# A change to a kernel

A Trainium2 kernel in raw Bass. Each change is traced through the code before it is run; then its result is given, and at the end why.

## The inputs

From the reference program:

~~~python
D_MODEL = 1024
BATCH = 1
SEQ = 1024
DEPTH = 2
DEC_BATCH = 8
DEC_SEQ = 4
PAST_LEN = 2048
PAGE_SIZE = 128
N_EVEN = (DEPTH + 1) // 2
N_ODD = DEPTH // 2
W_CONV = D_MODEL // 2
CONV_WIDTH = 31
N_HEADS = 8
HEAD_DIM = 64
KV_HEADS = 2
GROUP = N_HEADS // KV_HEADS
W_ATTN = N_HEADS * HEAD_DIM
KV_W = 2 * KV_HEADS * HEAD_DIM
CMP_STRIDE = 16
CMP_BLOCK = 2 * CMP_STRIDE
SEL_BLOCK = 64
N_SEL = 16
WINDOW = 512
Q_BLOCK = 128
W_POOL = D_MODEL
POOL_WINDOWS = (2, 4, 8, 16)
N_POOL_GROUPS = 4
POOL_GROUP_W = W_POOL // N_POOL_GROUPS
POOL_MAX = 16
LN_EPS = 1e-5
NEG_INF = -1e30
SEL_FORCE = 1e9
DEEPNORM_ALPHA = (2 * DEPTH) ** 0.25
DEEPNORM_BETA = (8 * DEPTH) ** -0.25
EVEN_SPLITS = (W_CONV, W_CONV, W_CONV, W_ATTN, KV_W, KV_W, KV_W, 3 * N_HEADS, W_ATTN)
E_IN = 3 * W_CONV + 2 * W_ATTN + 3 * KV_W + 3 * N_HEADS
kernel_name = 'hybrid_conv_nsa_pool_decoder_step'
~~~

The reference program's inputs, by name, type and shape:

~~~text
x_prompt: float32 [1, 1024, 1024]
x_sample: float32 [8, 4, 1024]
cache_kv_cmp: float32 [1, 160, 128, 2, 2, 64]
cache_kv_sel: float32 [1, 160, 128, 2, 2, 64]
state_win_kv: float32 [1, 8, 512, 2, 2, 64]
state_conv: float32 [1, 8, 30, 512]
state_pool: float32 [1, 8, 15, 1024]
page_table: int32 [8, 16]
w_in_even: float32 [1, 1024, 3352]
w_cmp: float32 [1, 32, 2, 2, 64]
conv_w: float32 [1, 31, 512]
conv_b: float32 [1, 512]
conv_ln_g: float32 [1, 512]
conv_ln_b: float32 [1, 512]
w_out_even: float32 [1, 1024, 1024]
w_in_odd: float32 [1, 1024, 2048]
w_pool_grp: float32 [1, 4, 256, 256]
pool_scale: float32 [1, 1024]
w_out_odd: float32 [1, 1024, 1024]
ln_g: float32 [2, 1024]
ln_b: float32 [2, 1024]
~~~

## The kernel

This version passes the check below. Parts that the changes do not touch are left out, as marked.

~~~python
from contextlib import ExitStack
import numpy as np
import concourse.bass as bass
from concourse import mybir
F32 = mybir.dt.float32
F32R = mybir.dt.float32r
BF16 = mybir.dt.bfloat16
I32 = mybir.dt.int32
ALU = mybir.AluOpType
ACT = mybir.ActivationFunctionType
AX = mybir.AxisListType.X
P = 128
D = 1024
SEQ = 1024
DB, DS = 8, 4
NSAMP = DB * DS
T = SEQ + NSAMP
CH = T // 3
KT = D // P
NTT = SEQ // P + 1
WC = 512
CW = 31
HD = 64
GROUP = 4
PAST, PAGE = 2048, 128
NPG = PAST // PAGE
CSTR = 16
NCP = SEQ // CSTR - 1
NCS = (PAST + DS) // CSTR - 1
SELB = 64
NBLK = PAST // SELB
NFREE = NBLK - 2
NPICK = 16 - 3
WIN = 512
PMAX = 16
ALPHA = 4.0 ** 0.25
EPS = 1e-5
NEG = -1e30
SCALE = HD ** -0.5
O_VAL, O_GLU, O_AG, O_Q, O_KV, O_G, O_BG = 0, 512, 1024, 1536, 2048, 2816, 2840
E_IN = 3352
UW = CW - 1 + SEQ
US = CW - 1 + DS
VW = PMAX - 1 + SEQ
VS = PMAX - 1 + DS
NM = 26
M_KV, M_Q, M_AG, M_BG = 8, 14, 18, 22
LOW_DVE = (13, 25)
def tok(tt):
    return slice(tt * P, min(tt * P + P, T))
def ntok(tt):
    return min(P, T - tt * P)
def program(nc, x_prompt, x_sample, cache_kv_cmp, cache_kv_sel, state_win_kv, state_conv, state_pool, page_table,
# ... lines 54 to 57 left out
    with ctx:
        ctx.enter_context(nc.allow_non_contiguous_dma("small rows and relayouts"))
        base = (nc.sbuf_base + 31) // 32 * 32
        arena = ctx.enter_context(nc.sbuf_tensor("arena", [P, (206016 + 6368) // 4], F32))
        def at(name, shape, dt, off):
            return nc.alloc_sbuf_tensor_at(name, shape, dt, offset=base + off)
        def sems(*names):
            return [ctx.enter_context(nc.semaphore(n)) for n in names]
        dram = lambda name, shape, dt=F32: nc.dram_tensor(name, shape, dt, kind="Internal").ap()
# ... lines 67 to 69 left out
        PS = ctx.enter_context(nc.psum_tensor("PS", [P, 8, 512], F32))
        XH = at("XH", [P, KT, T], F32R, 0)
        XL = at("XL", [P, KT, T], F32R, 33792)
        XHf, XLf = XH[:].bitcast(F32), XL[:].bitcast(F32)
        Q = at("Q", [P, 4, T], F32, 67584)
        BG = at("BG", [P, 4, T], F32, 84480)
        KV = at("KV", [P, 6, T], F32, 101376)
        U = at("U", [P, 4, UW + DB * US], F32, 126720)
        AG = [at(f"AG{i}", [P, T], F32, o) for i, o in enumerate((126720, 132032, 193632, 197856))]
        Y = at("Y", [P, 4, T], F32, 147936)
        WRAW = at("WRAW", [P, 2, KT, P], F32, 164832)
        WH = at("WH", [P, 2, KT, P], F32R, 173024)
        WL = at("WL", [P, 2, KT, P], F32R, 181216)
        SIG = at("SIG", [P, T], F32, 189408)
        CTMP = at("CTMP", [P, 8, 256], F32, 193632)
        AB = at("AB", [P, 2, 2, 256], F32, 201824)
        WB = at("WB", [P, 32, 256], F32, 67584)
        XC = at("XC", [P, 2, 2048], F32, 147936)
        XIN = at("XIN", [P, 3, D], F32, 101376)
        ROWS = at("ROWS", [34, 512], F32, 101376 + 12288)
        WCR = at("WCR", [32, 256], F32, 101376 + 14336)
        PSR = at("PSR", [8, P], F32, 101376 + 15360)
        STC = at("STC", [120, 2, 512], F32, 101376 + 15872)
        cur = [206528]
        def const(name, shape, dt=F32):
            n = int(np.prod(shape[1:])) * (2 if dt == BF16 else 4)
            t = at(name, shape, dt, cur[0])
            cur[0] += (n + 31) // 32 * 32
            return t
# ... lines 99 to 101 left out
        SM = const("SM", [P, 208])
        ULAST_AT = cur[0]
        ULAST = const("ULAST", [P, 4, 62])
        idxf = const("idxf", [P, 40])
        idx = const("idx", [P, 32], I32)
        GTOK_AT = cur[0]
        GTOK = const("GTOK", [P, NTT, 24])
        KCT = const("KCT", [P, 2, 64])
        STAT = const("STAT", [P, 48])
        EPSC = const("EPSC", [P, 1])
        assert cur[0] <= 206016 + 6368, cur[0]
        VC = at("VC", [64, P], F32, ULAST_AT)
        CWT = SM[:, 0:136].rearrange("p (i k) -> p i k", i=4)
        WCT = SM[:, 136:200].rearrange("p (x j) -> p x j", x=2)
        PSC = SM[:, 200:208]
# ... lines 117 to 128 left out
        (s_dve, s_pool, s_out, s_gd) = sems("s_dve", "s_pool", "s_out", "s_gd")
# ... lines 130 to 135 left out
        UROW = at("UROW", [32, 2, 512], F32, 189408)
        G = at("G", [24, T], F32, 202304)
        SMP = at("SMP", [P, 2, DS, DB], F32, GTOK_AT)
        NSQ = 7
        SQ = at("SQ", [P, NSQ, CH], F32, 136256)
        RSTD = at("RSTD", [P, CH], F32, 136256 + NSQ * CH * 4)
        LN_BANK = ((6, 7, 6), (7, 6, 7))
        TM = at("TM", [P, NTT, 768], F32, 164832)
        def x_rows(tt):
            return xp_rows[tok(tt), :] if tt < NTT - 1 else xs_rows
# ... lines 146 to 165 left out
        def flat(banks):
            return banks.rearrange("p a c -> p (a c)")
        def samples(tile_cols):
            return tile_cols.rearrange("p (b t) -> p b t", b=DB)
# ... lines 170 to 221 left out
        def load_w(sp, m):
            at_col = 0
            for c, n in mm_cols(m):
                sp.dma_start(WRAW[:, m % 2, :, at_col:at_col + n], w_in[:, :, c:c + n]).then_inc(s_raw[m % 2], 16)
                at_col += n
        def low(eng, m):
            n = 24 if m == NM else P
            eng.wait_ge(s_wh, m + 1)
            eng.tensor_tensor(WL[:, m % 2, :, 0:n], WRAW[:, m % 2, :, 0:n], WH[:, m % 2, :, 0:n].bitcast(F32),
                              ALU.subtract).then_inc(s_wl, 1)
        def pool_program(po):
            k = [0]
            def link(ins):
                k[0] += 1
                ins.then_inc(s_pool, 1)
                po.wait_ge(s_pool, k[0])
# ... lines 238 to 247 left out
            def gather(n):
                b, hf = n // 2, n % 2
                if n >= 2:
                    po.wait_ge(s_xcfree, n - 1)
                o = 8 + 8 * hf + b
                po.indirect_dma_start(out=XC[:, n % 2, :], out_offset=None, in_=cmp_halves,
                                      in_offset=bass.IndirectOffsetOnAxis(ap=idx[:, o:o + 1], axis=0))\
                    .then_inc(s_xc[n % 2], 16)
# ... lines 256 to 281 left out
            def high(m):
                act.wait_ge(s_raw[m % 2], raw_need[m])
                if m >= 2:
                    act.wait_ge(s_mm, m - 1)
                n = 24 if m == NM else P
                act.activation(WH[:, m % 2, :, 0:n], WRAW[:, m % 2, :, 0:n], ACT.Copy).then_inc(s_wh, 1)
# ... lines 288 to 324 left out
            def square(n):
                c, i = n // 4, n % 4
                act.wait_ge(s_yc, c + 1)
                if n >= NSQ:
                    act.wait_ge(s_sqr, n - NSQ + 1)
                act.activation(SQ[:, n % NSQ, :], Y[:, i, c * CH:c * CH + CH], ACT.Square).then_inc(s_sq, 1)
            def deviation(c):
                act.wait_ge(s_sqr, 4 * c + 4)
                if c:
                    act.wait_ge(s_yn, 4 * c)
                act.activation(RSTD[:, :], PS[:, LN_BANK[1][c], 0:CH], ACT.Sqrt, bias=EPSC[:, :]).then_inc(s_stdc, 1)
# ... lines 336 to 367 left out
            def link(ins):
                k[0] += 1
                ins.then_inc(s_dve, 1)
                v.wait_ge(s_dve, k[0])
# ... lines 372 to 398 left out
            def glu(i):
                v.wait_ge(s_ev, 2 + 2 * i + 2)
                v.tensor_tensor(U[:, i, CW - 1:UW], U[:, i, CW - 1:UW], SIG[:, 0:SEQ], ALU.mult)
                us = samples(U[:, i, UW:])[:, :, CW - 1:US]
                link(v.tensor_tensor(us, us, SIG[:, SEQ:T].rearrange("p (b t) -> p b t", b=DB), ALU.mult))
                v.tensor_copy(ULAST[:, i, 0:CW - 1], U[:, i, SEQ:UW])
                v.tensor_copy(ULAST[:, i, CW - 1:].rearrange("p (b t) -> p b t", b=DB), us).then_inc(s_u, 1)
# ... lines 406 to 528 left out
            def product(slot, mcols):
                b0 = 3 * slot
                for kk in range(KT):
                    for n, (w, x) in enumerate(((WH, XH), (WH, XL), (WL, XH))):
                        for c in range(3):
                            ins = pe.matmul(PS[0:mcols, b0 + c, 0:CH], w[:, slot, kk, 0:mcols], x[:, kk, c * CH:(c + 1) * CH],
                                            start=(kk == 0 and n == 0), stop=(kk == KT - 1 and n == 2))
                return ins
            def mean(c):
                if c == 2:
                    pe.wait_ge(s_yc, 1)
                for i in range(4):
                    ins = pe.matmul(PS[:, LN_BANK[0][c], 0:CH], meanm[:, :], Y[:, i, c * CH:(c + 1) * CH], start=(i == 0),
                                    stop=(i == 3))
                ins.then_inc(s_mean, 1)
            def variance(c):
                if c == 0:
                    pe.wait_ge(s_yc, 2)
                elif c == 1:
                    pe.wait_ge(s_yc, 3)
                else:
                    pe.wait_ge(s_stdc, 1)
                for i in range(4):
                    pe.wait_ge(s_sq, 4 * c + i + 1)
                    pe.matmul(PS[:, LN_BANK[1][c], 0:CH], meanm[:, :], SQ[:, (4 * c + i) % NSQ, :], start=(i == 0),
                              stop=(i == 3)).then_inc(s_sqr, 1)
            def one(m):
                pe.wait_ge(s_wl, m + 1)
                pe.wait_ge(s_ev, m + 1)
                product(m % 2, 24 if m == NM else P).then_inc(s_mm, 1)
# ... lines 559 to 599 left out
        PRS = at("PRS", [P, GROUP, SEQ], F32, 16896)
        PRW = at("PRW", [P, GROUP, WIN + P], F32, 50688)
        PRC = at("PRC", [P, GROUP, 64], F32, 60928)
        PT = at("PT", [P, 2, 512], F32, 61952)
        MASKC = at("MASKC", [P, SEQ], BF16, 200800)
        MASKW = at("MASKW", [P, WIN + P], BF16, 202848)
        NMX, DEN, RCP = (STAT[:, 12 * i:12 * i + 12] for i in range(3))
        CMPB, SELBR, WINB = 0, 1, 2
        UNITS = [(qt, gp, br) for qt in range(SEQ // P) for gp in range(2) for br in (SELBR, WINB, CMPB)]
        NP = 2 * len(UNITS)
        NO = 2 * (SEQ // P)
        QBD = at("QBD", [P, DB, 32], F32, 122496)
        SE = at("SE", [P, 64], F32, 124320)
        GR = SE[:, 0:6].rearrange("p (a c) -> p a c", a=2)
        TCOL = SE[:, 6:7]
# ... lines 615 to 617 left out
        EMX, ENM, EDN, ERC = (SE[:, 27 + 4 * i:31 + 4 * i] for i in range(4))
        TI = at("TI", [P, 8], I32, 124320 + 256)
        NEWM = at("NEWM", [P, 2, NSAMP], F32, 124608)
        PTN = at("PTN", [NSAMP, 2, 64], F32, 124864)
        LOW = at("LOW", [P, 8], F32, 125376)
        GSM = at("GSM", [P, P], F32, 125408)
        KCA = at("KCA", [P, DB, 256], F32, 101376)
        KCB = [at("KCB0", [P, 4, 256], F32, 192480), at("KCB1", [P, 4, 256], F32, 196576)]
        KCTS = at("KCTS", [P, 4, 2, P], F32, 159488)
        LT = at("LT", [P, NFREE, NFREE], F32, 114048)
        RG = at("RG", [P, NFREE, NFREE], F32, 192480)
        RE = at("RE", [P, NFREE, NFREE], F32, 196096)
        RING = at("RING", [P, 2, 4096], F32, 126720)
        KTS = at("KTS", [P, 2, 512], F32, 114048)
        SS = at("SS", [P, PAST + NSAMP], F32, 192480)
        SW = at("SW", [P, WIN + NSAMP], F32, 204128)
        PTS = at("PTS", [P, 16, 64], F32, 159488)
        PTW = at("PTW", [P, 4, 64], F32, 163584)
        M128, PC, PTC, OS = (TM[:, 2 * i:2 * i + 2, 512:640] for i in range(4))
        M32, CNT, SCR = (TM[:, 2 * i:2 * i + 2, 256:288] for i in range(3))
        def window(b):
            return TM[:, 4 * (b % 2):4 * (b % 2) + 4, 0:256]
        (s_qbd, s_kab, s_gr, s_wc0, s_wc1, s_kc, s_cnm, s_cex, s_pcn, s_pcg, s_rank, s_snm, s_eex, s_ern, s_esc, s_pvb, s_lt,
         s_gsm2, s_xf, s_xe) = sems(
            "s_qbd", "s_kab", "s_gr", "s_wc0", "s_wc1", "s_kc", "s_cnm", "s_cex", "s_pcn", "s_pcg", "s_rank", "s_snm", "s_eex",
            "s_ern", "s_esc", "s_pvb", "s_lt", "s_gsm2", "s_xf", "s_xe")
        s_wc = [s_wc0, s_wc1]
        s_ring = sems("s_ring0", "s_ring1")
        def key_tiles(u):
            qt, _, br = UNITS[u]
            return {SELBR: list(range(qt + 1)), WINB: list(range(max(0, qt - 4), qt + 1)), CMPB: [0]}[br]
        def nkeys(u):
            return NCP if UNITS[u][2] == CMPB else P * len(key_tiles(u))
        def banks_each(u):
            return -(-nkeys(u) // 512)
        def probs(u, x, k0, n):
            return {SELBR: PRS, WINB: PRW, CMPB: PRC}[UNITS[u][2]][:, x, k0:k0 + n]
        def mask_of(u):
            qt, _, br = UNITS[u]
            n = nkeys(u)
            if br == CMPB:
                return mask_cmp[:, 56 - 8 * qt:56 - 8 * qt + NCP]
            if br == WINB and qt >= 4:
                return MASKW[:, :]
            return MASKC[:, SEQ - n:SEQ]
        PV_PARTS = 4
        SAMPLE = [(("kca",), 12000, 0)]
        for a in range(2):
            SAMPLE += [(("kct", a), 2500, 600), (("take", ("kct", a)), 700, 0)]
        SAMPLE += [(("csc",), 1300, 1600), (("cmax",), 900, 0), (("cexp",), 1200, 0), (("cnorm",), 1200, 0),
                   (("gs",), 1300, 600), (("take", ("gs",)), 700, 0),
                   (("pct",), 1500, 300), (("take", ("pct",)), 500, 0)]
        SAMPLE += [(("rank", a, n), 2500, 0) for a in range(2) for n in range(3)]
        for gi in range(4):
            for i in range(5):
                for b in (2 * gi, 2 * gi + 1):
                    first = i == 0 and b == 2 * gi
                    SAMPLE += [(("kt", b, i), (24000 if gi else 2500) if first else 1300, 600), (("take", ("kt", b, i)), 700, 0)]
                SAMPLE += [(("sc", gi, i), 1300, 700), (("take", ("sc", gi, i)), 700, 0)]
            SAMPLE += [(("new", gi), 1300, 500), (("take", ("new", gi)), 500, 0),
                       (("low", gi), 900, 0), (("sexp", gi), 800, 0), (("srec", gi), 3000, 0), (("sscale", gi), 400, 0)]
            for i in range(3):
                SAMPLE += [(("pt", gi, i), 1300 if i else 4000, 700), (("take", ("pt", gi, i)), 700, 0)]
            SAMPLE += [(("pv", gi, k), 0 if k else 1300, 1600) for k in range(PV_PARTS)]
            if gi < 3:
                SAMPLE.append((("gather", gi + 1), 0, 0))
            SAMPLE.append((("take", ("pv", gi, PV_PARTS - 1)), 700, 0))
            if gi % 2:
                SAMPLE += [(("ot", gi // 2), 1300, 300), (("take", ("ot", gi // 2)), 500, 0)]
        BANK7 = [x[1] for x, _, _ in SAMPLE if x[0] == "take"]
        BANK7.insert(2, ("csc",))
        filled = {x: n + 1 for n, x in enumerate(BANK7)}
        def emptied(x):
            if x == ("csc",):
                return s_cex, 2
            return s_xe, filled[x] - (filled[x] > filled[("csc",)])
        ORDER = []
        turn_unit, unit_last_turn, scores_end = [], {}, {}
        todo = [(u, i) for u in range(len(UNITS)) for i in range(len(key_tiles(u)))]
        at_ns, pair, since, later, to_exp, to_rcp, scaled = 0, 0, 0, [], [], [], -1
        nxt_sample, sample_at = 0, SAMPLE[0][1]
        LAG = 5000
        while pair < NP or todo or nxt_sample < len(SAMPLE):
            if pair == NP and not todo:
                at_ns = max(at_ns, sample_at)
            while nxt_sample < len(SAMPLE) and sample_at <= at_ns:
                x, _, cost = SAMPLE[nxt_sample]
                ORDER.append(x)
                at_ns += cost
                nxt_sample += 1
                if nxt_sample < len(SAMPLE):
                    sample_at = at_ns + SAMPLE[nxt_sample][1]
            if pair == NP and not todo:
                ORDER += later
                later = []
                continue
            u, i = todo[0] if todo else (len(UNITS), 0)
# ... lines 715 to 717 left out
            if ready and (since < 2 or not slot_free):
                ORDER.append(("T", len(turn_unit), u, i))
                turn_unit.append(u)
                unit_last_turn[u] = len(turn_unit) - 1
                todo.pop(0)
# ... lines 723 to 725 left out
            else:
                ORDER.append(("S", pair))
                at_ns += nkeys(pair // 2) * 2 + 150
                if pair % 2:
                    scores_end[pair // 2] = at_ns
                to_exp = [pair]
                pair += 1
                since = 0
                turned_branch = False
            ORDER += [("E", p) for p in exp_now] + [("C", p) for p in rcp_now]
            scaled = max([scaled] + rcp_now)
            if pair == NP and to_exp:
                ORDER += [("C", p) for p in to_rcp] + [("E", NP - 1), ("C", NP - 1)]
                scaled, to_exp, to_rcp = NP - 1, [], []
            ORDER += later
            later = [("O", u // 3)] if turned_branch else []
            if pair == NP and not todo:
                ORDER.append(("F",))
        NB = 4
        row_bank, row_waits, holder, nxt = [], [], {}, 0
        for j in range(2 * NP):
            n = banks_each(j // 4)
            nxt = (nxt + n - 1) // n * n % NB
            row_waits.append(max(holder.get(nxt + i, -1) for i in range(n)))
            row_bank.append(nxt)
            for i in range(n):
                holder[nxt + i] = j
            nxt = (nxt + n) % NB
        def scores_of(p, h):
            u, b0 = p // 2, row_bank[2 * p + h]
            return flat(PS[:, b0:b0 + banks_each(u), :])[:, 0:nkeys(u)]
        def stat(p, h):
            return 2 * (p % 6) + h
        def evac_count(t):
            return (s_pted, t // 2 + 1) if t % 2 == 0 else (s_ptea, t // 2 + 1)
        def rows_of(b):
            return slice(32 * (b % 4), 32 * (b % 4) + 32)
        def grp_rows(gi):
            return slice(64 * (gi % 2), 64 * (gi % 2) + 64)
        def pe_attention(pe):
            pending = [None]
            def values(t, u, i):
                qt, gp, br = UNITS[u]
                pe.wait_ge(*evac_count(t))
                first = br == SELBR and i == 0
                n = 2 * qt + gp
                if first and n:
                    pe.wait_ge(s_om, n)
                kt = key_tiles(u)[i]
                for h in range(2):
                    hb = HD * h
                    v, rows = {SELBR: (TM[:, kt, 384 + hb:384 + hb + HD], P), WINB: (TM[:, kt, 640 + hb:640 + hb + HD], P),
                               CMPB: (VC[0:NCP, hb:hb + HD], NCP)}[br]
                    ins = pe.matmul(PS[hb:hb + HD, 6, 256 * gp:256 * gp + 256], v, PT[0:rows, t % 2, 256 * h:256 * h + 256],
                                    start=first, stop=(br == CMPB))
                ins.then_inc(s_pv, 1)
            def flush():
                if pending[0]:
                    values(*pending[0])
                pending[0] = None
            def bank7_free(x):
                if filled[x] > 1:
                    pe.wait_ge(*emptied(BANK7[filled[x] - 2]))
            def sample(x):
                if x[0] == "kct":
                    bank7_free(x)
                    pe.wait_ge(s_kc, x[1] + 1)
                    for j in range(4):
                        ins = pe.transpose(PS[:, 7, j * P:j * P + NCS], KCA[0:NCS, 4 * x[1] + j, 0:P], ident[0:NCS, 0:NCS])
                    ins.then_inc(s_xf, 1)
                elif x[0] == "csc":
                    bank7_free(x)
                    pe.wait_ge(s_qbd, 1)
                    for b in range(DB):
                        ins = pe.matmul(PS[rows_of(b), 7, b // 4 * P:b // 4 * P + NCS], QBD[:, b, :], KCTS[:, b % 4, b // 4, 0:NCS],
                                        start=True, stop=True)
                    ins.then_inc(s_xf, 1)
                elif x[0] == "gs":
                    bank7_free(x)
                    pe.wait_ge(s_gsm2, 1)
# ... lines 806 to 808 left out
                    ins.then_inc(s_xf, 1)
                elif x[0] == "pct":
                    bank7_free(x)
                    pe.wait_ge(s_pcg, 2)
                    for a in range(2):
                        ins = pe.transpose(PS[:, 7, a * P:a * P + P], PC[:, a, :], ident[:, :])
                    ins.then_inc(s_xf, 1)
                elif x[0] == "kt":
                    _, b, i = x
                    bank7_free(x)
# ... lines 819 to 825 left out
                    ins.then_inc(s_xf, 1)
                elif x[0] == "sc":
                    bank7_free(x)
                    for b in (2 * x[1], 2 * x[1] + 1):
                        ins = pe.matmul(PS[rows_of(b), 7, :], QBD[:, b, :], KTS[:, b % 2, :], start=True, stop=True)
                    ins.then_inc(s_xf, 1)
                elif x[0] == "new":
                    bank7_free(x)
                    for n, keys in enumerate((KV[:, 2, SEQ:T], KV[:, 4, SEQ:T])):
                        for b in (2 * x[1], 2 * x[1] + 1):
                            ins = pe.matmul(PS[rows_of(b), 7, n * NSAMP:n * NSAMP + NSAMP], QBD[:, b, :], keys, start=True, stop=True)
                    ins.then_inc(s_xf, 1)
                elif x[0] == "pt":
                    _, gi, i = x
                    r = grp_rows(gi)
# ... lines 841 to 850 left out
                    ins.then_inc(s_xf, 1)
                elif x[0] == "pv":
                    _, gi, part = x
                    if part == 0:
                        bank7_free(("pv", gi, PV_PARTS - 1))
                    terms = []
                    for n in range(23):
                        for b in (2 * gi, 2 * gi + 1):
# ... lines 859 to 866 left out
                            else:
                                p, w = PTC[0:NCS, b // 4, rows_of(b)], KCA[0:NCS, b, P:256]
                            terms.append((n, b, p, w))
                    for n, b, p, w in terms[12 * part:12 * part + 12]:
                        ins = pe.matmul(PS[rows_of(b), 7, 0:P], p, w, start=(n == 0), stop=(n == 22))
                    if part == PV_PARTS - 1:
                        ins.then_inc(s_pvb, 1)
                elif x[0] == "ot":
                    bank7_free(x)
                    pe.transpose(PS[:, 7, 0:P], OS[:, x[1], :], ident[:, :]).then_inc(s_xf, 1)
            pe.wait_ge(s_stdc, 3)
            pe.wait_ge(s_gtok, 1)
            pe.wait_ge(s_tm, NTT)
            for ev in ORDER:
                if ev[0] == "S":
                    p = ev[1]
# ... lines 883 to 915 left out
        def evacuate_turn(eng, copy, t, u, sem):
            eng.wait_ge(s_tpt, t + 1)
            if t >= 2:
                eng.wait_ge(s_pv, t - 1)
            rows = NCP if UNITS[u][2] == CMPB else P
            copy(PT[0:rows, t % 2, :], PS[0:rows, 4 + t % 2, :]).then_inc(sem, 1)
        def act_attention(act):
            copy = lambda o, i: act.activation(o, i, ACT.Copy)
            act.wait_ge(s_al, 4)
            def exponential(p):
                u = p // 2
                if u >= 3:
                    act.wait_ge(s_tpt, unit_last_turn[u - 3] + 1)
                for h in range(2):
                    c = stat(p, h)
                    act.wait_ge(s_nm, 2 * p + h + 1)
                    act.activation(probs(u, 2 * (p % 2) + h, 0, nkeys(u)), scores_of(p, h), ACT.Exp, bias=NMX[:, c:c + 1],
                                   scale=-1.0, accum_out=DEN[:, c:c + 1]).then_inc(s_exp, 1)
            def sample(x):
                if x[0] == "cexp":
                    act.wait_ge(s_stored, 1)
                    for a in range(2):
                        act.wait_ge(s_cnm, a + 1)
                        act.activation(PC[:, a, 0:NCS], PS[:, 7, a * P:a * P + NCS], ACT.Exp, bias=ENM[:, a:a + 1], scale=SCALE,
                                       accum_out=EDN[:, a:a + 1]).then_inc(s_cex, 1)
                elif x[0] == "sexp":
                    gi = x[1]
                    r = grp_rows(gi)
                    act.wait_ge(s_snm, gi + 1)
                    for i, t in enumerate((SS, SW)):
                        act.activation(t[r, :], t[r, :], ACT.Exp, bias=ENM[r, 2 + i:3 + i], scale=-1.0,
                                       accum_out=EDN[r, 2 + i:3 + i]).then_inc(s_eex, 1)
                elif x[0] == "take" and x[1][0] in ("kct", "pct", "kt", "pt"):
                    x = x[1]
                    act.wait_ge(s_xf, filled[x] - len([y for y in BANK7[:filled[x]] if y[0] == "pv"]))
                    if x[0] == "kct":
                        ins = copy(KCTS[:, :, x[1], 0:NCS], PS[:, 7, :].rearrange("p (b n) -> p b n", b=4)[:, :, 0:NCS])
                    elif x[0] == "pct":
                        ins = copy(PTC[:, :, :], PS[:, 7, 0:2 * P].rearrange("p (a r) -> p a r", a=2))
                    elif x[0] == "kt":
                        act.wait_ge(s_rank, 2)
                        ins = copy(KTS[:, x[1] % 2, :], PS[:, 7, :])
                    elif x[2] < 2:
                        ins = copy(PTS[:, 8 * x[2]:8 * x[2] + 8, :], PS[:, 7, :].rearrange("p (j r) -> p j r", j=8))
                    else:
                        copy(PTW[:, :, :], PS[:, 7, 0:256].rearrange("p (j r) -> p j r", j=4))
                        ins = copy(PTN[:, :, :], PS[0:NSAMP, 7, 256:384].rearrange("p (j r) -> p j r", j=2))
                    ins.then_inc(s_xe, 1)
            for ev in ORDER:
                if ev[0] == "E":
                    exponential(ev[1])
# ... lines 967 to 971 left out
        def dve_attention(v, link):
            def recip(p):
                c = stat(p, 0)
                d = DEN[:, c:c + 2]
                v.wait_ge(s_exp, 2 * p + 2)
                if UNITS[p // 2][2] == CMPB:
                    link(v.tensor_scalar(d, d, 1e-30, None, ALU.max))
                v.reciprocal(RCP[:, c:c + 2], d).then_inc(s_rc, 1)
            def lowest(out, in0, mask, acc):
                return v.tensor_tensor_reduce(out=out, in0=in0, in1=mask, scale=-SCALE, scalar=1e27, op0=ALU.add, op1=ALU.min,
                                              accum_out=acc)
            def sample(x):
                if x[0] == "kca":
                    v.wait_ge(s_kab, 16 * 5)
                    for a in range(2):
                        k = KCA[0:NCS, 4 * a:4 * a + 4, :]
                        v.tensor_tensor(k, k, KCB[a][0:NCS, :, :], ALU.add).then_inc(s_kc, 1)
                    v.wait_ge(s_kc, 2)
                elif x[0] == "cmax":
                    v.wait_ge(s_stored, 1)
                    v.memset(PC[:, :, NCS:P], 0.0)
                    v.wait_ge(s_xf, filled[("csc",)])
                    for a in range(2):
                        link(v.tensor_reduce(EMX[:, a:a + 1], PS[:, 7, a * P:a * P + NCS], AX, ALU.max))
                        v.tensor_scalar(ENM[:, a:a + 1], EMX[:, a:a + 1], -SCALE, None, ALU.mult).then_inc(s_cnm, 1)
                elif x[0] == "cnorm":
                    for a in range(2):
                        v.wait_ge(s_cex, a + 1)
                        link(v.reciprocal(ERC[:, a:a + 1], EDN[:, a:a + 1]))
                        v.tensor_scalar(PC[:, a, 0:NCS], PC[:, a, 0:NCS], ERC[:, a:a + 1], None, ALU.mult).then_inc(s_pcn, 1)
                elif x == ("take", ("gs",)):
                    v.wait_ge(s_gr, 32)
                    link(v.memset(M32[:, :, :], 0.0))
                    v.wait_ge(s_xf, filled[("gs",)])
                    for a in range(2):
                        ins = v.tensor_reduce(SCR[:, a, :], PS[:, 7, a * P:a * P + P].rearrange("p (k e) -> p k e", e=4)[:, :, 0:3],
                                              AX, ALU.add)
                    ins.then_inc(s_xe, 1)
                    for a in range(2):
                        v.tensor_scalar(PC[:, a, :], PC[:, a, :], GR[:, a, 0:1], None, ALU.mult).then_inc(s_pcg, 1)
                    v.wait_ge(s_pcg, 2)
                elif x[0] == "rank":
                    _, a, n = x
                    me = SCR[:, a, 1:1 + NFREE].unsqueeze(2).to_broadcast([P, NFREE, NFREE])
# ... lines 1016 to 1023 left out
                    else:
                        link(v.tensor_reduce(CNT[:, a, 0:NFREE], RG[:, :, :], AX, ALU.add))
                        link(v.tensor_scalar(M32[:, a, 1:1 + NFREE], CNT[:, a, 0:NFREE], NPICK - 0.5, NEG, ALU.is_gt, ALU.mult))
                        v.tensor_copy(M128[:, a, :].rearrange("p (k e) -> p k e", e=4),
                                      M32[:, a, :].unsqueeze(2).to_broadcast([P, NBLK, 4])).then_inc(s_rank, 1)
                        v.wait_ge(s_rank, a + 1)
                elif x[0] == "low":
                    gi = x[1]
                    r = grp_rows(gi)
                    v.wait_ge(*emptied(("new", gi)))
                    v.tensor_reduce(ENM[r, 2:3], LOW[r, 0:5], AX, ALU.min)
                    v.tensor_reduce(ENM[r, 3:4], LOW[r, 5:7], AX, ALU.min).then_inc(s_snm, 1)
                elif x[0] == "srec":
                    r = grp_rows(x[1])
                    v.wait_ge(s_eex, 2 * x[1] + 2)
                    v.reciprocal(ERC[r, 2:4], EDN[r, 2:4]).then_inc(s_ern, 1)
                elif x[0] == "take" and x[1][0] in ("sc", "new", "pv", "ot"):
                    x = x[1]
                    gi = x[1]
                    r, a = grp_rows(gi), gi // 2
                    if x[0] == "pv":
                        v.wait_ge(s_pvb, gi + 1)
                        v.tensor_copy(OS[r, a, :], PS[r, 7, 0:P]).then_inc(s_xe, 1)
                        return
                    v.wait_ge(s_xf, filled[x] - len([y for y in BANK7[:filled[x]] if y[0] == "pv"]))
                    if x[0] == "sc" and x[2] < 4:
                        i = x[2]
                        lowest(SS[r, i * 512:i * 512 + 512].rearrange("p (j n) -> p j n", j=4),
                               PS[r, 7, :].rearrange("p (j n) -> p j n", j=4),
                               M128[r, a, :].unsqueeze(1).to_broadcast([64, 4, P]), LOW[r, i:i + 1]).then_inc(s_xe, 1)
                    elif x[0] == "sc":
                        oldest = PS[r, 7, :].rearrange("p (k n) -> p k n", k=4)[:, :, 0]
                        link(v.tensor_tensor(oldest, oldest, WM4[r, :], ALU.add))
                        lowest(SW[r, 0:WIN], PS[r, 7, :], MASKC[r, 0:WIN], LOW[r, 5:6]).then_inc(s_xe, 1)
                    elif x[0] == "new":
                        lowest(SS[r, PAST:], PS[r, 7, 0:NSAMP], NEWM[r, a, :], LOW[r, 4:5])
                        lowest(SW[r, WIN:], PS[r, 7, NSAMP:2 * NSAMP], NEWM[r, a, :], LOW[r, 6:7]).then_inc(s_xe, 1)
# ... lines 1061 to 1068 left out
            v.wait_ge(s_masks, 1)
            for ev in ORDER:
                if ev[0] == "S":
                    p = ev[1]
# ... lines 1073 to 1093 left out
        def pool_attention(po, link):
            def gather(b):
                po.indirect_dma_start(out=RING[:, b % 2, :], out_offset=None, in_=sel_chunks,
                                      in_offset=bass.IndirectOffsetOnAxis(ap=idx[:, 24 + b:25 + b], axis=0))\
                    .then_inc(s_ring[b % 2], 16)
# ... lines 1099 to 1112 left out
            scaled_pairs = 0
            for ev in ORDER:
                if ev[0] == "C":
                    scaled_pairs += 1
# ... lines 1117 to 1120 left out
                    for h in range(2):
                        c = (GROUP * h + 2 * gp + p % 2) * 3 + br
                        x = probs(u, 2 * (p % 2) + h, 0, nkeys(u))
                        po.tensor_scalar(x, x, RCP[:, stat(p, h):stat(p, h) + 1], GTOK[:, qt, c:c + 1], ALU.mult, ALU.mult)\
                            .then_inc(s_scl, 1)
                elif ev[0] == "sscale":
                    gi = ev[1]
                    r, a = grp_rows(gi), gi // 2
# ... lines 1129 to 1152 left out
        def dve_sample_early(v, link):
# ... lines 1154 to 1165 left out
            new = NEWM[:, :, :].rearrange("p a (b t) -> p (a b) t", t=DS)
            v.tensor_tensor(new, new, NM4.unsqueeze(1).to_broadcast([P, 2 * DB, DS]), ALU.add).then_inc(s_qbd, 1)
            v.wait_ge(s_qbd, 1)
        (s_iota,) = sems("s_iota")
# ... lines 1170 to 1189 left out
        def act_join(act):
            act.wait_ge(s_sc, 2 * NP)
            act_out_weights(act, 0, range(4))
            act.wait_ge(s_done_attn, 1)
            for tt in range(NTT):
                act.activation(XH[:, 4:8, tok(tt)], BG[:, :, tok(tt)], ACT.Copy).then_inc(s_oh, 1)
            act.wait_ge(s_ol, NTT)
            act_out_weights(act, 0, range(4, KT))
        def dve_join(v):
            def low(tt):
                v.wait_ge(s_oh, tt + 1)
                v.tensor_tensor(XL[:, 4:8, tok(tt)], BG[:, :, tok(tt)], XHf[:, 4:8, tok(tt)], ALU.subtract).then_inc(s_ol, 1)
            dve_out_weight(v, 1)
            low(0)
            dve_out_weight(v, 3)
            for tt in range(1, NTT):
                low(tt)
            dve_out_weight(v, 5)
            dve_out_weight(v, 7)
        WOH = at("WOH", [P, KT, D], F32R, 67584)
        WOL = at("WOL", [P, KT, D], F32R, 101376)
        WOR = [at("WOR0", [P, 4, D], F32, 134144), at("WOR1", [P, 4, D], F32, 139520)]
        XR = [at("XR0", [P, 2, D], F32, 150528), at("XR1", [P, 2, D], F32, 155904)]
        R = [at("R0", [P, 3, D], F32, 134144), at("R1", [P, 3, D], F32, 139520)]
        GB = at("GB", [P, 2, D], F32, 189408)
        BST = at("BST", [P, 2, 16], F32, 197600)
        names = ("wor0", "wor1", "wor2", "wor3", "woh", "wol", "wod", "gb", "xr0", "xr1", "y", "res", "var", "std", "nrm", "aff", "xt",
                 "xh", "xl", "st0", "st1", "st2", "rq")
        OUT = dict(zip(names, sems(*[f"s_o_{n}" for n in names])))
        LEFT = dict(wor0=48, wor1=48, wor2=48, wor3=48, woh=KT, wol=KT // 2, gb=32, xr0=16 * 5, xr1=16 * 4, y=NTT, res=NTT, var=NTT, std=NTT,
                    nrm=NTT, aff=NTT, xt=0, xh=0, xl=0, st0=48, st1=48, st2=48, rq=NTT)
        def wait_out(eng, layer, name, value):
            eng.wait_ge(OUT[name], value + (LEFT[name] if layer else 0))
        def wait_wol(eng, layer, kk):
            if layer:
                wait_out(eng, 1, "wol", kk + 1)
            else:
                eng.wait_ge(OUT[("wol", "wod")[kk % 2]], kk // 2 + 1)
        x1_rows = lambda tt: x1_dram[tok(tt), :]
        y_rows = lambda tt: y_prompt[0][tok(tt), :] if tt < NTT - 1 else y_sample.rearrange("b t d -> (b t) d")
        RES_IN = (x_rows, x1_rows)
        RES_OUT = (x1_rows, y_rows)
        W_OUT = (w_out_even[0], w_out_odd[0])
# ... lines 1233 to 1251 left out
        def sp_out_tiles(sp, layer):
            s = OUT
            for tt in range(NTT):
                n = ntok(tt)
                if tt + 2 < NTT:
                    wait_out(sp, layer, "res", tt + 1)
                    sp.dma_start(XR[layer][0:ntok(tt + 2), tt % 2, :], RES_IN[layer](tt + 2)).then_inc(s[f"xr{tt % 2}"], 16)
                wait_out(sp, layer, "aff", tt + 1)
                sp.dma_start(RES_OUT[layer](tt), R[layer][0:n, tt % 3, :]).then_inc(s[f"st{tt % 3}"], 16)
        def sp_out_end(sp, layer):
            for i in range(3):
                wait_out(sp, layer, f"st{i}", 16 * (NTT // 3))
        def act_out_weights(act, layer, kks=range(KT)):
            s = OUT
            for kk in kks:
                extra = kk // 4 if layer == 0 else 0
                wait_out(act, layer, f"wor{kk % 4}", 16 * (kk // 4 + 1 + extra))
                act.activation(WOH[:, kk, :], WOR[layer][:, kk % 4, :], ACT.Copy).then_inc(s["woh"], 1)
        def dve_out_weight(v, kk):
            wait_out(v, 0, "woh", kk + 1)
            v.tensor_tensor(WOL[:, kk, :], WOR[0][:, kk % 4, :], WOH[:, kk, :].bitcast(F32), ALU.subtract).then_inc(OUT["wod"], 1)
        def pool_out_weights(po, layer):
            s = OUT
            for kk in (range(KT) if layer else range(0, KT, 2)):
                wait_out(po, layer, "woh", kk + 1)
                if layer and kk:
                    po.wait_ge(s_ml, kk)
                po.tensor_tensor(WOL[:, kk, :], WOR[layer][:, kk % 4, :], WOH[:, kk, :].bitcast(F32), ALU.subtract)\
                    .then_inc(s["wol"], 1)
        def pe_out(pe, layer):
            s = OUT
            def turn(tt):
                n = ntok(tt)
                wait_out(pe, layer, "aff", tt + 1)
                if tt >= 2:
                    wait_out(pe, layer, "xl", 2 * (tt - 1))
                for hf in range(2):
                    for j in range(4):
                        ins = pe.transpose(PS[:, 4 + 2 * (tt % 2) + hf, j * P:j * P + n],
                                           R[layer][0:n, tt % 3, (4 * hf + j) * P:(4 * hf + j + 1) * P], ident[0:n, 0:n])
                    ins.then_inc(s["xt"], 1)
# ... lines 1293 to 1311 left out
        def dve_out(v, link, layer):
            s = OUT
            def low(tt):
                n = ntok(tt)
                for hf in range(2):
                    wait_out(v, layer, "xh", 2 * tt + hf + 1)
                    v.tensor_tensor(XL[:, 4 * hf:4 * hf + 4, tok(tt)],
                                    PS[:, 4 + 2 * (tt % 2) + hf, :].rearrange("p (k t) -> p k t", k=4)[:, :, 0:n],
                                    XHf[:, 4 * hf:4 * hf + 4, tok(tt)], ALU.subtract).then_inc(s["xl"], 1)
            for tt in range(NTT):
# ... lines 1322 to 1334 left out
                link(v.bn_aggr(st[:, 12:14], st[:, 0:12].rearrange("p (a c) -> p a c", a=2)))
                v.tensor_scalar(st[:, 14:15], st[:, 13:14], EPS, None, ALU.add).then_inc(s["var"], 1)
                if layer == 0 and tt >= 3:
                    low(tt - 3)
# ... lines 1339 to 1346 left out
            def high(tt):
                n = ntok(tt)
                for hf in range(2):
                    wait_out(act, layer, "xt", 2 * tt + hf + 1)
                    act.activation(XH[:, 4 * hf:4 * hf + 4, tok(tt)],
                                   PS[:, 4 + 2 * (tt % 2) + hf, :].rearrange("p (k t) -> p k t", k=4)[:, :, 0:n],
                                   ACT.Copy).then_inc(s["xh"], 1)
# ... lines 1354 to 1362 left out
        def pool_out(po, layer):
            s = OUT
            wait_out(po, layer, "gb", 32)
            for tt in range(NTT):
                r = R[layer][0:ntok(tt), tt % 3, :]
                wait_out(po, layer, "nrm", tt + 1)
                po.tensor_tensor(r, r, GB[0:ntok(tt), 0, :], ALU.mult).then_inc(s["rq"], 1)
                wait_out(po, layer, "rq", tt + 1)
                po.tensor_tensor(r, r, GB[0:ntok(tt), 1, :], ALU.add).then_inc(s["aff"], 1)
        V = at("V", [P, KT, VW + DB * VS], F32, 67584)
        GT = at("GT", [P, KT, T], F32, 105696)
        SA = at("SA", [P, VW + DB * VS], F32, 139488)
        SB = at("SB", [P, VW + DB * VS], F32, 144256)
        GRAW = at("GRAW", [P, 8, 256], F32, 149056)
        VLAST = at("VLAST", [P, KT, 47], F32, 157248)
        STP = at("STP", [120, D], F32, 197728)
        VROW = at("VROW", [NSAMP, 2, D], F32, 197728)
        GH = at("GH", [P, 8, 256], F32R, 173024)
        GL = at("GL", [P, 8, 256], F32R, 181216)
        RT = at("RT", [P, 16], F32, 158784)
        RTI = at("RTI", [P, 16], F32, 158848)
# ... lines 1384 to 1390 left out
        def load_w2(sp, m):
            sp.dma_start(WRAW[:, m % 2, :, :], w_in2[:, :, m * P:m * P + P]).then_inc(s_raw2[m % 2], 16)
# ... lines 1393 to 1454 left out
            def high(m):
                act.wait_ge(s_raw2[m % 2], 16 * (m // 2 + 1))
                if m >= 2:
                    act.wait_ge(s_mm2, m - 1)
                act.activation(WH[:, m % 2, :, :], WRAW[:, m % 2, :, :], ACT.Copy).then_inc(s_wh2, 1)
# ... lines 1460 to 1491 left out
        def pool_mixer_weights(po):
            for m in range(2):
                po.wait_ge(s_wh2, m + 1)
                po.tensor_tensor(WL[:, m, :, :], WRAW[:, m, :, :], WH[:, m, :, :].bitcast(F32), ALU.subtract).then_inc(s_wl2, 1)
            pool_out(po, 0)
            for m in range(2, NM2):
                po.wait_ge(s_wh2, m + 1)
                po.tensor_tensor(WL[:, m % 2, :, :], WRAW[:, m % 2, :, :], WH[:, m % 2, :, :].bitcast(F32),
                                 ALU.subtract).then_inc(s_wl2, 1)
            po.wait_ge(s_gh, 1)
            po.tensor_tensor(GL[:, :, :], GRAW[:, :, :], GH[:, :, :].bitcast(F32), ALU.subtract).then_inc(s_gl, 1)
# ... lines 1503 to 1561 left out
        def sp_late(sp):
            sp_sample(sp)
            sp.wait_ge(s_pvb, DB // 2)
            sp_out_loads(sp, 0)
            sp_mixer(sp)
            sp_out_end(sp, 0)
            sp.wait_ge(s_d, KT)
            sp.wait_ge(s_gl, 1)
            sp_out_loads(sp, 1)
            sp_out_tiles(sp, 1)
            sp_out_end(sp, 1)
        (s_done_attn,) = sems("s_done_attn")
        def pool_late(po, link):
            pool_sample_early(po, link)
            pool_attention(po, link)
            pool_out_weights(po, 0)
            pool_mixer_weights(po)
            pool_out_weights(po, 1)
            pool_out(po, 1)
        def act_late(act):
            act_attention(act)
            act_join(act)
            act_mixer(act)
            act_out(act, 1)
        def dve_late(v, link):
            dve_sample_early(v, link)
            dve_attention(v, link)
            dve_join(v)
            dve_out(v, link, 0)
            dve_mixer(v, link)
            dve_out(v, link, 1)
        def pe_late(pe):
            pe_attention(pe)
            pe.wait_ge(s_done_attn, 1)
            pe_out(pe, 0)
            pe_mixer(pe)
            pe.wait_ge(s_ml, KT)
            pe_out(pe, 1)
        block = ctx.enter_context(nc.Block())
        @block.sync
        def _(sp):
            sp_program(sp)
        @block.gpsimd
        def _(po):
            pool_program(po)
        @block.scalar
        def _(act):
            act_program(act)
        @block.vector
        def _(v):
            dve_program(v)
        @block.tensor
        def _(pe):
            pe_program(pe)
_INS = ['x_prompt', 'x_sample', 'cache_kv_cmp', 'cache_kv_sel', 'state_win_kv', 'state_conv', 'state_pool', 'page_table',
        'w_in_even', 'w_cmp', 'conv_w', 'conv_b', 'conv_ln_g', 'conv_ln_b', 'w_out_even', 'w_in_odd', 'w_pool_grp',
        'pool_scale', 'w_out_odd', 'ln_g', 'ln_b']
_OUTS = [(1, SEQ, D), (DB, DS, D),
         (1, 1, SEQ, 2, 2, HD), (1, 1, SEQ, 2, 2, HD), (1, 1, WIN, 2, 2, HD), (1, 1, CW - 1, WC), (1, 1, PMAX - 1, D),
         (1, DB, DS, 2, 2, HD), (1, DB, DS, 2, 2, HD), (1, DB, WIN, 2, 2, HD), (1, DB, CW - 1, WC), (1, DB, PMAX - 1, D)]
def kernel(**inputs):
# ... lines 1623 to 1626 left out
    for name in _INS:
        a = np.ascontiguousarray(inputs[name])
        arrays["in_" + name] = a
        args.append(nc.dram_tensor("in_" + name, a.shape, mybir.dt.from_np(a.dtype), kind="ExternalInput").ap())
    for i, shape in enumerate(_OUTS):
        args.append(nc.dram_tensor(f"out_{i}", shape, F32, kind="ExternalOutput").ap())
# ... lines 1633 to 1636 left out
~~~

## The check

Each version is built for the chip and then run in the instruction-level simulator with its race detector on. The run must end, and the outputs must be finite and agree with the reference within bounds. A version can fail by a data race, a semaphore race, a deadlock, NaN or inf, wrong values, a read of memory that it has not written, or a refusal by the build. The simulator fills memory that was never written with NaN and refuses most reads of bytes that still belong to an earlier tile.

## Change 1, to the kernel above

~~~diff
--- before.py
+++ after.py
@@ -663,27 +663,26 @@
         PV_PARTS = 4
         SAMPLE = [(("kca",), 12000, 0)]
         for a in range(2):
-            SAMPLE += [(("kct", a), 2500, 600), (("take", ("kct", a)), 700, 0)]
-        SAMPLE += [(("csc",), 1300, 1600), (("cmax",), 900, 0), (("cexp",), 1200, 0), (("cnorm",), 1200, 0),
-                   (("gs",), 1300, 600), (("take", ("gs",)), 700, 0),
-                   (("pct",), 1500, 300), (("take", ("pct",)), 500, 0)]
-        SAMPLE += [(("rank", a, n), 2500, 0) for a in range(2) for n in range(3)]
+            SAMPLE += [(("kct", a), 1000 if a else 2000, 600), (("take", ("kct", a)), 0, 0)]
+        SAMPLE += [(("csc",), 1000, 1600), (("cmax",), 0, 0), (("cexp",), 0, 0), (("cnorm",), 0, 0),
+                   (("gs",), 4000, 600), (("take", ("gs",)), 0, 0), (("pct",), 1500, 300), (("take", ("pct",)), 0, 0)]
+        SAMPLE += [(("rank", a, n), 2000, 0) for a in range(2) for n in range(3)]
         for gi in range(4):
             for i in range(5):
                 for b in (2 * gi, 2 * gi + 1):
                     first = i == 0 and b == 2 * gi
-                    SAMPLE += [(("kt", b, i), (24000 if gi else 2500) if first else 1300, 600), (("take", ("kt", b, i)), 700, 0)]
-                SAMPLE += [(("sc", gi, i), 1300, 700), (("take", ("sc", gi, i)), 700, 0)]
-            SAMPLE += [(("new", gi), 1300, 500), (("take", ("new", gi)), 500, 0),
-                       (("low", gi), 900, 0), (("sexp", gi), 800, 0), (("srec", gi), 3000, 0), (("sscale", gi), 400, 0)]
+                    SAMPLE += [(("kt", b, i), (16000 if gi else 2000) if first else 1000, 600), (("take", ("kt", b, i)), 0, 0)]
+                SAMPLE += [(("sc", gi, i), 1000, 700), (("take", ("sc", gi, i)), 0, 0)]
+            SAMPLE += [(("new", gi), 1000, 500), (("take", ("new", gi)), 0, 0),
+                       (("low", gi), 0, 0), (("sexp", gi), 500, 0), (("srec", gi), 2500, 0), (("sscale", gi), 0, 0)]
             for i in range(3):
-                SAMPLE += [(("pt", gi, i), 1300 if i else 4000, 700), (("take", ("pt", gi, i)), 700, 0)]
-            SAMPLE += [(("pv", gi, k), 0 if k else 1300, 1600) for k in range(PV_PARTS)]
+                SAMPLE += [(("pt", gi, i), 1000 if i else 2500, 700), (("take", ("pt", gi, i)), 0, 0)]
+            SAMPLE += [(("pv", gi, k), 100 if k else 1000, 1600) for k in range(PV_PARTS)]
             if gi < 3:
                 SAMPLE.append((("gather", gi + 1), 0, 0))
-            SAMPLE.append((("take", ("pv", gi, PV_PARTS - 1)), 700, 0))
+            SAMPLE.append((("take", ("pv", gi, PV_PARTS - 1)), 0, 0))
             if gi % 2:
-                SAMPLE += [(("ot", gi // 2), 1300, 300), (("take", ("ot", gi // 2)), 500, 0)]
+                SAMPLE += [(("ot", gi // 2), 1000, 300), (("take", ("ot", gi // 2)), 0, 0)]
         BANK7 = [x[1] for x, _, _ in SAMPLE if x[0] == "take"]
         BANK7.insert(2, ("csc",))
         filled = {x: n + 1 for n, x in enumerate(BANK7)}
@@ -741,6 +740,7 @@
             later = [("O", u // 3)] if turned_branch else []
             if pair == NP and not todo:
                 ORDER.append(("F",))
+        ORDER += later
         NB = 4
         row_bank, row_waits, holder, nxt = [], [], {}, 0
         for j in range(2 * NP):
@@ -934,8 +934,8 @@
             def sample(x):
                 if x[0] == "cexp":
                     act.wait_ge(s_stored, 1)
+                    act.wait_ge(s_cnm, 1)
                     for a in range(2):
-                        act.wait_ge(s_cnm, a + 1)
                         act.activation(PC[:, a, 0:NCS], PS[:, 7, a * P:a * P + NCS], ACT.Exp, bias=ENM[:, a:a + 1], scale=SCALE,
                                        accum_out=EDN[:, a:a + 1]).then_inc(s_cex, 1)
                 elif x[0] == "sexp":
@@ -992,8 +992,9 @@
                     v.memset(PC[:, :, NCS:P], 0.0)
                     v.wait_ge(s_xf, filled[("csc",)])
                     for a in range(2):
-                        link(v.tensor_reduce(EMX[:, a:a + 1], PS[:, 7, a * P:a * P + NCS], AX, ALU.max))
-                        v.tensor_scalar(ENM[:, a:a + 1], EMX[:, a:a + 1], -SCALE, None, ALU.mult).then_inc(s_cnm, 1)
+                        ins = v.tensor_reduce(EMX[:, a:a + 1], PS[:, 7, a * P:a * P + NCS], AX, ALU.max)
+                    link(ins)
+                    v.tensor_scalar(ENM[:, 0:2], EMX[:, 0:2], -SCALE, None, ALU.mult).then_inc(s_cnm, 1)
                 elif x[0] == "cnorm":
                     for a in range(2):
                         v.wait_ge(s_cex, a + 1)
~~~

### Trace

1. The hunks, in order.
 - Hunk 1 (SAMPLE): delays and costs of the sample events change. Names and their relative order stay. It feeds ORDER, which `pe_attention`, `act_attention`, `dve_attention` and `pool_attention` all walk. Bank 7, s_xf, s_xe, s_pvb are involved only through position.
 - Hunk 2: `ORDER += later` after the scheduling loop; touches the tail of ORDER ("O" events).
 - Hunk 3 (`cexp`, ACT): `act.wait_ge(s_cnm, 1)` once before the loop, instead of `a + 1` inside it. Reads bank 7 and ENM[:, 0:2], writes PC and EDN.
 - Hunk 4 (`cmax`, DVE): two reduces, one link on the second, one `tensor_scalar` over two columns; s_cnm rises once.

2. SAMPLE contents. BANK7 is built from the "take" names in order: kct 0, kct 1, gs, pct, then kt, kt, sc and so on; `BANK7.insert(2, ("csc",))` puts csc third. No entry is added or removed, so filled is kct0=1, kct1=2, csc=3, gs=4, pct=5, as before. emptied(gs) is (s_xe, 3), emptied(pct) is (s_xe, 4), emptied(csc) is (s_cex, 2). The s_xf counts subtract only pv entries, and none moved. All bank 7 thresholds hold.

3. Can delay 0 put a take before its fill? In the loop, `ORDER.append(x)`, then `at_ns += cost`, then `sample_at = at_ns + SAMPLE[nxt_sample][1]`. For kct 0 the fill is appended, at_ns grows by 600, and sample_at equals at_ns, so the take is appended in the same while. It still follows its fill. ACT then blocks on `act.wait_ge(s_xf, ...)` sooner than before, which costs time only.

4. Does blocking sooner close a cycle? An iteration adds samples, then S or T, then E and C, then O. PE at S p may need banks freed by E p-1, which can stand just after S p in ORDER. No sample stands between them, because samples are added only at the head of an iteration. ACT therefore reaches E p-1 past only samples whose PE part precedes S p. DVE at S p waits on PE, and its own earlier takes have their fills earlier on PE. Middle trip: kt(4,2) on PE waits for the drain of sc(·,1) on DVE; that take precedes it in ORDER, behind S and C events whose producers precede too. The body of the "S", "T" choice (lines 715 to 717 and 723 to 725) is left out; its printed condition uses `ready` and `slot_free`, and `scaled` is carried for it.

5. pv parts now have delay 100 for k > 0. After part 0, sample_at = at_ns + 100 exceeds at_ns, so S or T events may fall between parts. Is the accumulation broken? Parts write `PS[rows_of(b), 7, 0:P]` with `start=(n == 0)`, `stop=(n == 22)`. For gi=0 the rows are 0-31 and 32-63, two separate quadrants. Intervening score matmuls use row_bank below NB = 4, transposes banks 4 and 5, values bank 6. The Trainium skill limits a start's clear to the written bank and quadrants, so bank 7 partial sums survive. The next bank 7 filler is after part 3 in PE order. The slices are 12*part to 12*part+12 of 46 terms: 0-11, 12-23, 24-35, 36-45, so all are issued. The s_pvb increment stays on part 3, and the gather event still follows it.

6. Buffers whose reuse might have leaned on the old spacing.
 - KTS (114048) overlies LT; the kt take has `act.wait_ge(s_rank, 2)`.
 - SS (192480) overlies RG and RE; the first sc take follows rank on DVE, and it needs kt takes that waited on s_rank 2.
 - PTS overlies KCTS; the ACT pt take waits on an s_xf count that in-order PE reaches only after csc.
 - OS is read by ot, whose bank7_free waits for the pv copy.
 - ENM[r, 2:4] from low is written again for a later group in the other rows, or two groups on after s_eex. Line-by-line waits close these.
 - DEN and NMX rings of 6 pairs: E waits on `unit_last_turn[u - 3] + 1`, so the ring is guarded dynamically.

7. Tail: previously the last O was flushed by `if pair == NP and not todo: ORDER += later`, reached only if samples outlast attention. Shorter samples may all be placed first. Then the last T sets `later = [("O", u // 3)]`, F is appended, and the loop ends with O pending. The new line appends it after F. Could O appear twice? The drain branch sets `later = []`, so with samples left the new line adds nothing. F precedes O, so the value matmuls held in PE's pending are available to flush before O. This closes in both cases; the F and O handlers are left out.

8. If samples finish before attention, does the output stage start too early? `sp.wait_ge(s_pvb, DB // 2)` lets output loads begin while prompt attention may still run. WOR0 covers 134144-150528 and XR0 150528-158720, inside RING, whose last reader is pv of gi 3, so s_pvb = 4 covers it. GB 189408-197600 overlies TM tile 8 (189408-192480) and SS; prompt key tiles stop at 7, and SS was read by pt before pv. TM tiles 0-7 end at 189408, untouched. WOH kk 0-3 covers 67584-83968, inside Q, and `act.wait_ge(s_sc, 2 * NP)` guards it. WOH kk 4-7 reaches BG, and `act.wait_ge(s_done_attn, 1)` guards it against attention, the later `act.wait_ge(s_ol, NTT)` against the reads of BG in `dve_join`. WOL kk 0 overlies KCA, read by pv; it needs woh, which needs a load made after s_pvb 4. The s_done_attn increment is left out; whether it covers the last O is not visible.

9. Hunk 4 values. `ENM[:, 0:2]` and `EMX[:, 0:2]` are the a=0 and a=1 columns within four-column slices (SE 31-32 and 27-28). Both reduces wrote them before the scale. Is the a=0 reduce covered, having no increment? The link waits on the a=1 reduce. The Trainium skill makes VectorE's queue strict FIFO, and names one intervening DVE op as removing a stale read; here the link's semaphore on a later op covers the earlier reduce. `low` uses the same pairing with one increment on s_snm, and glu with a link on its second multiply. The reduces write distinct columns and read bank 7 on one engine.

10. Hunk 3: s_cnm now reaches 1 in total, and the sole printed wait asks for 1. A leftover wait for 2 would hang, but neither printed handler has one. The single increment is on the `tensor_scalar` after both reduces, so ACT's bank 7 reads come after both DVE reads; that removes an overlap between engines on bank 7. s_cex still gets two increments, so cnorm's `a + 1` waits and emptied(csc) hold. The memset of `PC[:, :, NCS:P]` (column 127) is earlier on DVE and disjoint from columns 0-126.

11. Weighing: no fault found. The riskiest new access is the scale reading EMX column 0 after a link on the other reduce, closed by `link(ins)` on an in-order engine. The second risk is the new ORDER interleaving with left-out handlers, closed by the dynamic waits and by `ORDER += later`. The forecast is a pass.

Verdict before the run: it passes the check (chance of passing: 84 in 100).

### Result

The version passed the check. It also gave the right result on a Trainium2 chip.

## Why change 1 passed

A near version failed with a data race:

~~~text
PsumBankConflict: PSUM bank conflict (core 0): Activation READ(PS) and the earlier DVE READ(PS) both use PSUM bank 7, partitions 0-31, and nothing orders them: the earlier instruction is DVE instruction #523 and engine Activation is only synchronized with DVE instructions through #522.
Prior Instruction I-3490 : DVE TensorReduce out=[dt.float32@SE_98_set+28:[[64, 128], [1, 1]]] in=[dt.float32@PS_set+3712:[[4096, 128], [1, 127]]] op=AluOpType.max axis=AxisListType.X  update:S[s_dve]++1
[cut]
~~~

From that version to this one:

~~~diff
--- before.py
+++ after.py
@@ -741,4 +741,5 @@
             if pair == NP and not todo:
                 ORDER.append(("F",))
+        ORDER += later
         NB = 4
         row_bank, row_waits, holder, nxt = [], [], {}, 0
@@ -934,6 +935,6 @@
                 if x[0] == "cexp":
                     act.wait_ge(s_stored, 1)
+                    act.wait_ge(s_cnm, 1)
                     for a in range(2):
-                        act.wait_ge(s_cnm, a + 1)
                         act.activation(PC[:, a, 0:NCS], PS[:, 7, a * P:a * P + NCS], ACT.Exp, bias=ENM[:, a:a + 1], scale=SCALE,
                                        accum_out=EDN[:, a:a + 1]).then_inc(s_cex, 1)
@@ -992,6 +993,7 @@
                     v.wait_ge(s_xf, filled[("csc",)])
                     for a in range(2):
-                        link(v.tensor_reduce(EMX[:, a:a + 1], PS[:, 7, a * P:a * P + NCS], AX, ALU.max))
-                        v.tensor_scalar(ENM[:, a:a + 1], EMX[:, a:a + 1], -SCALE, None, ALU.mult).then_inc(s_cnm, 1)
+                        ins = v.tensor_reduce(EMX[:, a:a + 1], PS[:, 7, a * P:a * P + NCS], AX, ALU.max)
+                    link(ins)
+                    v.tensor_scalar(ENM[:, 0:2], EMX[:, 0:2], -SCALE, None, ALU.mult).then_inc(s_cnm, 1)
                 elif x[0] == "cnorm":
                     for a in range(2):
~~~

The fault that the near version shows is at `cexp`: ScalarE reads PSUM bank 7 just after VectorE's `cmax` reads it. The new `cmax` runs both `tensor_reduce` reads, then `link(ins)`, then one `tensor_scalar` that raises `s_cnm`. `act.wait_ge(s_cnm, 1)` therefore passes only after both reads.

The near version shows the danger. Its loop raised `s_cnm` after each column, so `act.wait_ge(s_cnm, a + 1)` released the first `activation` after the a=0 scale, while the a=1 reduce could still be reading. The message names that reduce: `SE_98_set+28` is EMX column 1, and `PS_set+3712` is 7*512+128, bank 7 with a=1. ScalarE was synchronized only through #522, likely the a=0 scale.

The rule is in the message and in the Trainium skill's PSUM page: two engines on one bank and quadrant collide, reads against reads and disjoint columns included. The columns being different therefore does not help. The near version is not run on a chip.

The same lines stood in the first passing kernel. There `cmax` and `cexp` had delays of 900 and 1200, so other ORDER events likely lay between them, and a ScalarE wait such as the one on `s_nm` may have ordered the reads; the lines that raise `s_nm` are left out. The near version had neither this pairing nor, likely, that gap.

The trace in hindsight. The forecast was right. Step 10 decided it: the one increment follows both reduces, which "removes an overlap between engines on bank 7". It did not connect the zero delays to the loss of the old protection. Step 1 is wrong in one word: no costs change, since the third field of every SAMPLE entry is the same before and after, and only the delays move; nothing later rests on it. The PASS settles the doubts in steps 4 and 7 about order and the tail, and the unseen coverage of `s_done_attn` in step 8, for this version. Step 4 rested on the left-out choice between S and T, step 7 on the left-out F and O handlers. Step 6 rested on left-out VectorE lines for NMX, since the quoted wait stands before ScalarE's DEN write and NMX is written elsewhere.

To carry over. When a schedule change brings two engines' reads of one PSUM bank closer together, check that the increment which releases the second engine follows the first engine's last access to that bank and quadrant, not merely the column being consumed.
